# A change to a kernel

A Trainium2 kernel in Tile. Each change is traced through the code before it is run; then its result is given, and at the end why.

## The inputs

From the reference program:

~~~python
D_MODEL = 2048
BATCH = 1
SEQ = 512
DEPTH = 1
HEAD_DIM = 64
D_MIX = D_MODEL
SWA_HEADS = D_MIX // (2 * HEAD_DIM)
SWA_KV_HEADS = SWA_HEADS // 4
SB_HEADS = D_MIX // (2 * HEAD_DIM)
GQA_GROUP = SWA_HEADS // SWA_KV_HEADS
WINDOW = 128
BLOCK = 128
N_BUCKETS = 32
MAX_DISTANCE = 128
D_FF = 4 * D_MODEL
EPS = 1e-6
SWA_Q_W = SWA_HEADS * HEAD_DIM
SWA_KV_W = SWA_KV_HEADS * HEAD_DIM
SB_W = SB_HEADS * HEAD_DIM
D_IN = SWA_Q_W + 2 * SWA_KV_W + 3 * SB_W
D_CAT = SWA_Q_W + SB_W
kernel_name = "hymba_swa_sink_stickbreaking_sqrelu"
_drawn_inputs = setup_inputs
def setup_inputs(seed: int = 0) -> dict:
    key = jax.random.key(seed)
    ks = jax.random.split(key, 13)
    f32 = jnp.float32
    x = jax.random.normal(ks[0], (BATCH, SEQ, D_MODEL), f32)
    norm_attn_g = 1.0 + 0.02 * jax.random.normal(ks[1], (DEPTH, D_MODEL), f32)
    w_in = jax.random.normal(ks[2], (DEPTH, D_MODEL, D_IN), f32) * D_MODEL ** -0.5
    q_norm_g = 1.0 + 0.02 * jax.random.normal(ks[3], (DEPTH, HEAD_DIM), f32)
    k_norm_g = 1.0 + 0.02 * jax.random.normal(ks[4], (DEPTH, HEAD_DIM), f32)
    sinks = 0.5 * jax.random.normal(ks[5], (DEPTH, SWA_HEADS), f32)
    rel_bias = 0.5 * jax.random.normal(ks[6], (N_BUCKETS, SWA_HEADS), f32)
    swa_out_g = 1.0 + 0.02 * jax.random.normal(ks[7], (DEPTH, SWA_Q_W), f32)
    sb_out_g = 1.0 + 0.02 * jax.random.normal(ks[8], (DEPTH, SB_W), f32)
    w_out = jax.random.normal(ks[9], (DEPTH, D_CAT, D_MODEL), f32) * D_CAT ** -0.5
    norm_mlp_g = 1.0 + 0.02 * jax.random.normal(ks[10], (DEPTH, D_MODEL), f32)
    w_up = jax.random.normal(ks[11], (DEPTH, D_MODEL, D_FF), f32) * D_MODEL ** -0.5
    w_down = jax.random.normal(ks[12], (DEPTH, D_FF, D_MODEL), f32) * D_FF ** -0.5
    return {"x": x, "norm_attn_g": norm_attn_g, "w_in": w_in, "q_norm_g": q_norm_g,
            "k_norm_g": k_norm_g, "sinks": sinks, "rel_bias": rel_bias,
            "swa_out_g": swa_out_g, "sb_out_g": sb_out_g, "w_out": w_out,
            "norm_mlp_g": norm_mlp_g, "w_up": w_up, "w_down": w_down}
def setup_inputs(seed=0):
    import zlib
    import numpy as np
    out = dict(_drawn_inputs(seed))
    spreads = {}
    factors = {'q_norm_g': 4.68,
     'k_norm_g': 5.938,
     'sinks': 31.144,
     'swa_out_g': 76.833,
     'sb_out_g': 80.678,
     'norm_mlp_g': 14.3}
    for name, (base, spread) in spreads.items():
        noise = np.random.default_rng([zlib.crc32(name.encode()), seed]).standard_normal(out[name].shape)
        drawn = base * np.exp(spread * noise) if base else spread * noise
        out[name] = __import__('jax').numpy.asarray(drawn.astype(out[name].dtype))
    for name, factor in factors.items():
        out[name] = (out[name] * factor).astype(out[name].dtype)
    return out
~~~

## The kernel

This version passes the check below. Parts that the changes do not touch are left out, as marked.

~~~python
import math
from collections import deque
from contextlib import ExitStack
from functools import partial
import numpy as np
import concourse.bass as bass
import concourse.tile as tile
from concourse import mybir
from concourse._compat import with_exitstack
F32 = mybir.dt.float32
F32R = mybir.dt.float32r
AF = mybir.ActivationFunctionType
ALU = mybir.AluOpType
AX = mybir.AxisListType
PSUM = bass.MemoryType.PSUM
DRAM = bass.MemoryType.DRAM
P = 128
T = 512
NT = T // P
D = 2048
KD = D // P
DFF = 8192
DH = 64
NH = 16
NB = 32
QW, KVW, SBW = 1024, 256, 1024
O1, O2, O3, O4, O5 = QW, QW + KVW, QW + 2 * KVW, QW + 2 * KVW + SBW, QW + 2 * KVW + 2 * SBW
EPS = 1e-6
NEG = -1.0e30
RV = 384
LAG = 11
CHAIN = 3
LN_SCALE = 2.0 ** -44
def bias_select():
    max_exact = NB // 2
    d = np.arange(P)
    ratio = np.maximum(d, 1).astype(np.float32) / max_exact
    large = max_exact + (np.log(ratio) / math.log(128 / max_exact) * (NB - max_exact)).astype(np.int32)
    bucket = np.where(d < max_exact, d, np.minimum(large, NB - 1))
    e = np.zeros((NB + 1, RV), np.float32)
    for i in range(RV):
        dist = 255 - i
        if 0 <= dist < P:
            e[bucket[dist], i] = 1.0
        else:
            e[NB, i] = NEG
    return e
@with_exitstack
def hymba_layer(ctx: ExitStack, tc: tile.TileContext, x, norm_attn_g, w_in, q_norm_g, k_norm_g,
# ... lines 50 to 54 left out
    const = ctx.enter_context(tc.tile_pool(name="const", bufs=1))
    dram = ctx.enter_context(tc.tile_pool(name="dram", bufs=1, space=DRAM))
    wst = ctx.enter_context(tc.tile_pool(name="wst", bufs=4))
    whl = ctx.enter_context(tc.tile_pool(name="whl", bufs=4))
    sm = ctx.enter_context(tc.tile_pool(name="sm", bufs=4))
    pp = ctx.enter_context(tc.tile_pool(name="pp", bufs=4, space=PSUM))
    pa = ctx.enter_context(tc.tile_pool(name="pa", bufs=4, space=PSUM))
    odd, even, attn = ExitStack(), ExitStack(), ExitStack()
    big = {1: odd.enter_context(tc.tile_pool(name="big1", bufs=KD // 2)),
           0: even.enter_context(tc.tile_pool(name="big0", bufs=KD // 2))}
    edge = ctx.enter_context(tc.tile_pool(name="edge", bufs=1, side="right"))
    edge.tile([P, 120], F32, name="pad_right")
    once = attn.enter_context(tc.tile_pool(name="once", bufs=1, side="right"))
    qkp = attn.enter_context(tc.tile_pool(name="qkp", bufs=7, side="right"))
    vp = attn.enter_context(tc.tile_pool(name="vp", bufs=8, side="right"))
    wtp = attn.enter_context(tc.tile_pool(name="wtp", bufs=2, side="right"))
    wk = attn.enter_context(tc.tile_pool(name="wk", bufs=2, side="right"))
    def bank(name):
        return pa.tile([P, 512], F32, tag="pa", name=name)
    def split(st, hi, lo):
        cast = nc.scalar.copy(out=hi, in_=st)
        nc.vector.tensor_tensor(out=lo, in0=st, in1=hi.bitcast(F32), op=ALU.subtract)
        return cast
    def wchunk(load, name, perm=None):
        st = wst.tile([P, 2, 512], F32, tag="st", name=f"st_{name}")
        load(st)
        hi = whl.tile([P, 2, 512], F32R, tag="hi", name=f"hi_{name}")
        lo = whl.tile([P, 2, 512], F32R, tag="lo", name=f"lo_{name}")
        if perm is None:
            split(st, hi, lo)
        else:
# ... lines 86 to 90 left out
        return hi, lo
    last_in = [None]
    def cols(w, c0):
        v = w.rearrange("(k p) c -> p k c", p=P)
        def load(st, c):
            last_in[0] = nc.sync.dma_start(out=st, in_=v[:, 2 * c:2 * c + 2, c0:c0 + 512])
        return lambda c: partial(load, c=c)
    def mm3(ps, a, b, first, last):
        (ah, al), (bh, bl) = a, b
        nc.tensor.matmul(ps, ah, bh, start=first, stop=False)
        nc.tensor.matmul(ps, ah, bl, start=False, stop=False)
        nc.tensor.matmul(ps, al, bh, start=False, stop=last)
    ident = const.tile([P, P], F32, name="ident")
    nc.scalar.dma_start(out=ident, in_=eye)
    NG = 50
    gT = const.tile([P, NG], F32, name="gT")
    gin = wk.tile([16, P], F32, tag="wb", name="gin")
    nc.scalar.dma_start(out=gin, in_=norm_attn_g.rearrange("o (k p) -> (o k) p", p=P))
    xv = x.rearrange("(t p) c -> p t c", p=P)
    ss1 = const.tile([P, NT, 4], F32, name="ss1")
    hT = []
    kv_src = cols(w_in, O1)
    def xblock(n):
        xb = wtp.tile([P, NT, 512], F32, tag="wt", name=f"xb{n}")
        if n == 0:
            nc.sync.dma_start(out=xb[:, :, 0:256], in_=xv[:, :, 0:256])
            kv_parts.append(wchunk(kv_src(0), "kv0"))
            nc.sync.dma_start(out=xb[:, :, 256:512], in_=xv[:, :, 256:512])
        else:
            nc.sync.dma_start(out=xb, in_=xv[:, :, n * 512:(n + 1) * 512])
        return xb
    def xpose(n, xb):
        for kk in range(4):
            k = 4 * n + kk
            tr = bank(f"xt{k}")
            for t in range(NT):
                nc.tensor.transpose(tr[:, t * P:(t + 1) * P], xb[:, t, kk * P:(kk + 1) * P], ident)
            h = big[k % 2].tile([P, 2, T], F32R, tag="big", name=f"hT{k}")
            nc.scalar.mul(out=h[:, 0], in_=tr, mul=gT[:, k:k + 1])
            nc.vector.scalar_tensor_tensor(out=h[:, 1], in0=tr, scalar=gT[:, k:k + 1],
                                           in1=h[:, 0].bitcast(F32), op0=ALU.mult, op1=ALU.subtract)
            hT.append(h)
    def xsquares(n, xb):
        for t in range(NT):
            junk = wk.tile([P, 512], F32, tag="wd", name=f"jx{n}_{t}")
            nc.scalar.activation(out=junk, in_=xb[:, t], func=AF.Square, accum_out=ss1[:, t, n:n + 1])
    kv_parts = []
    gps = bank("gps")
    nc.tensor.transpose(gps[:, 0:16], gin, ident[0:16, 0:16])
    nc.vector.tensor_copy(out=gT[:, 0:16], in_=gps[:, 0:16])
    xbs = [xblock(0)]
    ps_kv = [pp.tile([P, 512], F32, tag="pp", name=f"ps_kv{m}") for m in range(4)]
    def kv_products(n, parts):
        for cc, (hi, lo) in enumerate(parts):
            for m in range(4):
                ms = slice(m * P, (m + 1) * P)
                for kk in range(2):
                    k = 4 * n + 2 * cc + kk
                    mm3(ps_kv[m], (hi[:, kk, ms], lo[:, kk, ms]), (hT[k][:, 0], hT[k][:, 1]), k == 0, k == KD - 1)
    for n in range(4):
        if n:
            kv_parts = [wchunk(kv_src(2 * n), f"kv{2 * n}")]
        if n + 1 < 4:
            xbs.append(xblock(n + 1))
        kv_parts.append(wchunk(kv_src(2 * n + 1), f"kv{2 * n + 1}"))
        xpose(n, xbs[n])
        if n + 1 < 4:
            kv_products(n, kv_parts)
        xsquares(n, xbs[n])
    graw = wk.tile([NG, P], F32, tag="wa", name="graw")
# ... lines 161 to 168 left out
    nc.tensor.transpose(gps2[:, 0:NG], graw, ident[0:NG, 0:NG])
    nc.vector.tensor_copy(out=gT[:, 16:NG], in_=gps2[:, 16:NG])
    nc.vector.tensor_scalar(out=gT[:, 48:49], in0=gT[:, 48:49], scalar1=0.125, scalar2=None, op0=ALU.mult)
    lnb = const.tile([P, 1], F32, name="lnb")
    nc.vector.memset(lnb, 0.5 * math.log(LN_SCALE))
    epsb = const.tile([P, 1], F32, name="epsb")
    nc.vector.memset(epsb, EPS * LN_SCALE)
    c15 = const.tile([P, 1], F32, name="c15")
    nc.vector.memset(c15, 1.5)
    ones2 = const.tile([P, 2], F32, name="ones2")
    nc.vector.memset(ones2, 1.0)
    bo32 = wk.tile([P, P], F32, tag="wb", name="bo32")
    nc.vector.memset(bo32, 0.0)
    for s in range(2):
        nc.vector.memset(bo32[s * DH:(s + 1) * DH, s * DH:(s + 1) * DH], 1.0 / DH)
    bo = const.tile([P, P], F32R, name="bo")
    nc.vector.tensor_copy(out=bo, in_=bo32)
    def rsqrt(ms, y, t1):
        nc.scalar.activation(out=y, in_=ms, func=AF.Ln, scale=LN_SCALE)
        nc.scalar.activation(out=y, in_=y, func=AF.Exp, scale=-0.5, bias=lnb)
        nc.scalar.square(out=t1, in_=y)
        nc.vector.tensor_tensor(out=t1, in0=ms, in1=t1, op=ALU.mult)
        nc.vector.tensor_scalar(out=t1, in0=t1, scalar1=-0.5, scalar2=1.5, op0=ALU.mult, op1=ALU.add)
        nc.vector.tensor_tensor(out=y, in0=y, in1=t1, op=ALU.mult)
    def rnorm(sums, n, r, name):
        ms = sm.tile([P, NT], F32, tag="ms", name=f"ms_{name}")
        t1 = sm.tile([P, NT], F32, tag="t1", name=f"t1_{name}")
        nc.vector.tensor_scalar(out=ms, in0=sums, scalar1=1.0 / n, scalar2=EPS, op0=ALU.mult, op1=ALU.add)
        rsqrt(ms, r, t1)
    def spread(r, dst, name):
        ps = bank(f"sp_{name}")
        for t in range(NT):
            nc.tensor.transpose(ps[:, t * P:(t + 1) * P], r[:, t:t + 1].broadcast_to([P, P]), ident)
        nc.vector.tensor_copy(out=dst, in_=ps)
    r1 = const.tile([P, NT], F32, name="r1")
    r1s = sm.tile([P, NT], F32, tag="rs", name="r1s")
    nc.vector.tensor_reduce(out=r1s, in_=ss1, axis=AX.X, op=ALU.add)
    rnorm(r1s, D, r1, "r1")
    rbc = once.tile([P, T], F32, name="rbc")
    spread(r1, rbc, "r1")
    kv_products(3, kv_parts)
    sel_sb = wk.tile([NB + 1, RV], F32, tag="wc", name="sel_sb")
    nc.scalar.dma_start(out=sel_sb, in_=sel)
    rb = const.tile([NB + 1, NH], F32, name="rb")
    nc.vector.memset(rb, 1.0)
    nc.scalar.dma_start(out=rb[0:NB], in_=rel_bias)
    sink = const.tile([P, NH], F32, name="sink")
# ... lines 216 to 218 left out
    rv = wk.tile([NH, RV], F32, tag="we", name="rv")
    nc.vector.tensor_copy(out=rv, in_=bps[0:NH, 0:RV])
    skew = dram.tile([NH, P, RV], F32, name="skew")
    nc.scalar.dma_start(out=skew, in_=rv.rearrange("h (o i) -> h o i", o=1).broadcast_to([NH, P, RV]))
    def bias_ap(h):
        a = skew[h]
        return bass.AP(tensor=a.tensor, offset=a.offset + P - 1, ap=[[RV - 1, P], [1, 2 * P]])
    chains, units, flight, clock = [], deque(), deque(), [0]
    def enqueue(pair_units):
        for u in pair_units:
            units.append((clock[0] + LAG, u))
    def pump():
        clock[0] += 1
        chains[:] = [g for g in chains if next(g, None) is not None]
        if clock[0] % 2:
            begun = bool(units) and units[0][0] <= clock[0]
            if begun:
                begin, end = units.popleft()[1]
                begin()
                flight.append(end)
            flight.append(None) if not begun and flight else None
        elif len(flight) > 1:
            end = flight.popleft()
            if flight[0] is None:
                flight.clear()
            end()
    def drain():
        while units or flight:
            pump()
    def group_T(src, name, evac, perm=None, after=None):
        ps, done = [pp.tile([P, 512], F32, tag="pp", name=f"ps_{name}{m}") for m in range(4)], []
        for c in range(KD // 2):
            hi, lo = wchunk(src(c), f"{name}{c}", perm)
            for m in range(4):
                ms = slice(m * P, (m + 1) * P)
                for kk in range(2):
                    k = 2 * c + kk
                    mm3(ps[m], (hi[:, kk, ms], lo[:, kk, ms]), (hT[k][:, 0], hT[k][:, 1]),
                        k == 0, k == KD - 1)
                if c == KD // 2 - 1:
                    done.append(evac(m, ps[m]))
                if m % 2:
                    pump()
# ... lines 262 to 264 left out
    def hilo(src, o):
        nc.scalar.copy(out=o[:, 0], in_=src)
        nc.gpsimd.tensor_tensor(out=o[:, 1], in0=src, in1=o[:, 0].bitcast(F32), op=ALU.subtract)
    def evacuated(ps, by, name):
        f = wk.tile([P, T], F32, tag="nf", bufs=4, name=f"f_{name}")
        nc.vector.scalar_tensor_tensor(out=f, in0=ps, scalar=by, in1=rbc, op0=ALU.mult, op1=ALU.mult)
        return f
    def normed(ps, gcol, name):
        qf = evacuated(ps, 1.0, name)
        o = qkp.tile([P, 2, T], F32R, tag="qk", name=f"hl_{name}")
        def chain():
            sq = wk.tile([P, T], F32, tag="wb", name=f"sq_{name}")
            nc.scalar.square(out=sq, in_=qf)
            sh = wk.tile([P, T], F32R, tag="wc", name=f"sh_{name}")
            nc.scalar.copy(out=sh, in_=sq)
            sl = wk.tile([P, T], F32R, tag="wd", name=f"sl_{name}")
            nc.vector.tensor_tensor(out=sl, in0=sq, in1=sh.bitcast(F32), op=ALU.subtract)
            for _ in range(CHAIN):
                yield True
            mp = bank(f"mp_{name}")
            nc.tensor.matmul(mp, bo, sh, start=True, stop=False)
            nc.tensor.matmul(mp, bo, sl, start=False, stop=True)
            y = wk.tile([P, T], F32, tag="wc", name=f"y_{name}")
            t1 = wk.tile([P, T], F32, tag="wd", name=f"qt_{name}")
            nc.scalar.activation(out=y, in_=mp, func=AF.Ln, scale=LN_SCALE, bias=epsb)
            nc.scalar.activation(out=y, in_=y, func=AF.Exp, scale=-0.5, bias=lnb)
            nc.scalar.square(out=t1, in_=y)
            nc.vector.scalar_tensor_tensor(out=t1, in0=mp, scalar=EPS, in1=t1, op0=ALU.add, op1=ALU.mult)
            nc.scalar.activation(out=t1, in_=t1, func=AF.Identity, scale=-0.5, bias=c15)
            nc.vector.scalar_tensor_tensor(out=qf, in0=qf, scalar=gT[:, gcol:gcol + 1], in1=y,
                                           op0=ALU.mult, op1=ALU.mult)
            nc.vector.tensor_tensor(out=qf, in0=qf, in1=t1, op=ALU.mult)
            hilo(qf, o)
        g = chain()
        next(g)
        chains.append(g)
        return o
    def scaled(ps, by, name):
        f = evacuated(ps, by, name)
        o = qkp.tile([P, 2, T], F32R, tag="qk", name=f"hl_{name}")
        hilo(f, o)
        return o
    oscr = dram.tile([2 * 8, P, T], F32, name="oscr")
    const.tile([P, 24], F32, name="pad_left")
    sm.tile([P, 32], F32, tag="pad", bufs=1, name="pad_small")
    S = [once.tile([P, T], F32, name=f"S{b}") for b in range(2)]
    def finish_o(av, branch, c, keep=False):
        if c == 0:
            nc.scalar.square(out=S[branch], in_=av)
        else:
            sq = wk.tile([P, T], F32, tag="we", name=f"osq{branch}_{c}")
            nc.scalar.square(out=sq, in_=av)
            nc.gpsimd.tensor_tensor(out=S[branch], in0=S[branch], in1=sq, op=ALU.add)
        if keep:
            return parts(av, branch, c)
        o = wk.tile([P, T], F32, tag="we", name=f"o{branch}_{c}")
        nc.scalar.copy(out=o, in_=av)
        nc.sync.dma_start(out=oscr[8 * branch + c], in_=o)
        return None
    def parts(src, branch, c):
        g = gT[:, 32 + 8 * branch + c:33 + 8 * branch + c]
        o = big[branch].tile([P, 2, T], F32R, tag="big", name=f"ohl{branch}_{c}")
        nc.scalar.mul(out=o[:, 0], in_=src, mul=g)
        nc.vector.scalar_tensor_tensor(out=o[:, 1], in0=src, scalar=g, in1=o[:, 0].bitcast(F32),
                                       op0=ALU.mult, op1=ALU.subtract)
        return o
    def fetch(branch, c):
        f = wk.tile([P, T], F32, tag="we", name=f"of{branch}_{c}")
        nc.sync.dma_start(out=f, in_=oscr[8 * branch + c])
        return parts(f, branch, c)
    def kv_evac(m, ps):
        if m < 2:
            return normed(ps, 49, f"k{m}")
        return evacuated(ps, 1.0, f"v{m}")
    kT0, kT1, vf0, vf1 = [kv_evac(m, ps_kv[m]) for m in range(4)]
    kT = [kT0, kT1]
    va = [vp.tile([P, KVW], F32, tag="v", name=f"va{t}") for t in range(NT)]
    def va_turn():
        yield True
        for t in range(NT):
            tr = bank(f"vt{t}")
            for m, f in enumerate((vf0, vf1)):
                nc.tensor.transpose(tr[:, m * P:(m + 1) * P], f[:, t * P:(t + 1) * P], ident)
            nc.vector.tensor_copy(out=va[t], in_=tr[:, 0:KVW])
    chains.append(va_turn())
    def swa_pair(g, m, q, turned):
        c = 4 * g + m
        k = kT[g]
        heads = (8 * g + m, 8 * g + m + 4)
        bias = []
        def load_bias():
            bias.append(wk.tile([P, 2, 2 * P], F32, tag="bias", bufs=4, name=f"bias{c}"))
            with tc.issue_after(last_in[0].ins):
                for s in range(2):
                    nc.sync.dma_start(out=bias[0][:, s], in_=bias_ap(heads[s]))
        prs_of = {}
        def scores(hf):
            sc = [bank(f"sc{c}_{hf}{s}") for s in range(2)]
            for nn in range(2):
                n = 2 * hf + nn
                k0 = max(n - 1, 0) * P
                o0 = nn * 256 if n else P
                for a, b in ((0, 0), (0, 1), (1, 0)):
                    for s in range(2):
                        rows = slice(s * DH, (s + 1) * DH)
                        nc.tensor.matmul(sc[s][:, o0:o0 + 256], q[rows, a, n * P:(n + 1) * P],
                                         k[rows, b, k0:k0 + 256],
                                         start=(a == 0 and b == 0), stop=(a == 1))
            return sc
        def softmax(hf, sc):
            prs = []
            bt = bias[0]
            for s in range(2):
                h = heads[s]
                pr = wk.tile([P, 2, 256], F32, tag=("wa", "wb")[s], name=f"pr{c}_{hf}{s}")
                scv = sc[s].rearrange("p (n k) -> p n k", n=2)
                if hf == 0:
                    nc.gpsimd.memset(pr[:, 0, 0:P], NEG)
                    nc.vector.tensor_tensor(out=pr[:, 0, P:], in0=scv[:, 0, P:], in1=bt[:, s, P:], op=ALU.add)
                    nc.vector.tensor_tensor(out=pr[:, 1], in0=scv[:, 1], in1=bt[:, s], op=ALU.add)
                else:
                    nc.vector.tensor_tensor(out=pr, in0=scv,
                                            in1=bt[:, s:s + 1].broadcast_to([P, 2, 256]), op=ALU.add)
                mx = sm.tile([P, 2], F32, tag="mx", name=f"mx{c}_{hf}{s}")
                nc.vector.tensor_reduce(out=mx, in_=pr, axis=AX.X, op=ALU.max)
                nm = sm.tile([P, 2], F32, tag="nm", name=f"nm{c}_{hf}{s}")
                nc.vector.tensor_scalar(out=nm, in0=mx, scalar1=sink[:, h:h + 1], scalar2=-1.0,
                                        op0=ALU.max, op1=ALU.mult)
                den = sm.tile([P, 2], F32, tag="den", name=f"den{c}_{hf}{s}")
                es = sm.tile([P, 2], F32, tag="es", name=f"es{c}_{hf}{s}")
                for nn in range(2):
                    nc.scalar.activation(out=pr[:, nn], in_=pr[:, nn], func=AF.Exp, bias=nm[:, nn:nn + 1],
                                         accum_out=den[:, nn:nn + 1])
                nc.scalar.activation(out=es, in_=nm, func=AF.Exp, bias=sink[:, h:h + 1])
                nc.vector.tensor_tensor(out=den, in0=den, in1=es, op=ALU.add)
                nc.vector.reciprocal(out=den, in_=den)
                for nn in range(2):
                    nc.gpsimd.tensor_scalar(out=pr[:, nn], in0=pr[:, nn], scalar1=den[:, nn:nn + 1],
                                            scalar2=1.0, op0=ALU.mult, op1=ALU.mult)
                prs.append(pr)
            return prs
        def turn(hf, prs):
            b0 = 1 if hf == 0 else 0
            f0 = 0 if hf == 0 else 3 * P
            for s in range(2):
                tr = bank(f"ptr{c}_{hf}{s}")
                prf = prs[s].rearrange("p n k -> p (n k)")
                for b in range(b0, 4):
                    nc.tensor.transpose(tr[:, b * P:(b + 1) * P], prf[:, b * P:(b + 1) * P], ident)
                nc.vector.tensor_copy(out=turned[m][:, s, f0:f0 + (4 - b0) * P], in_=tr[:, b0 * P:])
        def begin(hf):
            if hf == 0:
                load_bias()
            prs_of[hf] = softmax(hf, scores(hf))
        def end(hf):
            if hf == 0:
                turned[m] = wtp.tile([P, 2, 7 * P], F32, tag="wt", name=f"pt{c}")
            turn(hf, prs_of.pop(hf))
            if hf == 0 or m % 2 == 0:
                return
            for s in range(2):
                kv = slice((2 * g + s) * DH, (2 * g + s + 1) * DH)
                av = bank(f"av{c}_{s}")
                for j in (0, 2, 1, 3):
                    n = min(256, T - j * P)
                    for r in range(2):
                        nc.tensor.matmul(av[r * DH:(r + 1) * DH, j * P:j * P + n], va[j][:, kv],
                                         turned[m - 1 + r][:, s, j * 256:j * 256 + n],
                                         start=(j == 0), stop=(j == 3))
                finish_o(av, 0, 4 * g + 2 * s + m // 2)
        return [(partial(begin, hf), partial(end, hf)) for hf in range(2)]
    qperm = (lambda st: st.rearrange("p (s m d) -> p m s d", s=2, m=4, d=DH),
             lambda st: st.rearrange("p (m s d) -> p m s d", s=2, m=4, d=DH))
    for g in range(2):
        qs = group_T(cols(w_in, 512 * g), f"qa{g}_", lambda m, ps, g=g: normed(ps, 48, f"q{g}{m}"), perm=qperm)
        turned = {}
        for m in range(4):
            enqueue(swa_pair(g, m, qs[m], turned))
    def v_group(o):
        ps = [pp.tile([P, 512], F32, tag="pp", name=f"ps_v{o}{t}") for t in range(NT)]
        src = cols(w_in, O5 + 512 * o)
        vs = []
        for c in range(KD // 2):
            hi, lo = wchunk(src(c), f"v{o}_{c}")
            for t in range(NT):
# ... lines 450 to 453 left out
                if c == KD // 2 - 1:
                    v = vp.tile([P, 512], F32, tag="v", name=f"v{o}_{t}")
                    nc.scalar.mul(out=v, in_=ps[t], mul=r1[:, t:t + 1])
                    vs.append(v)
                if t % 2:
                    pump()
        return vs
    def sb_pair(c, q, k, vs, keep):
        wt, ws_of = [], {}
        def scores(i):
            wn = max((i + 1) * P, 256)
            sc = [bank(f"z{c}_{i}{s}") for s in range(2)]
            for a, b in ((0, 0), (0, 1), (1, 0)):
                for s in range(2):
                    rows = slice(s * DH, (s + 1) * DH)
                    nc.tensor.matmul(sc[s][:, 0:wn], q[rows, a, i * P:(i + 1) * P], k[rows, b, 0:wn],
                                     start=(a == 0 and b == 0), stop=(a == 1))
            return sc
        def weights(i, sc):
            w = (i + 1) * P
            dg = slice(i * P, (i + 1) * P)
            ws = []
            for s in range(2):
                z = sc[s][:, 0:w]
                a = wk.tile([P, 512], F32, tag=("wa", "wc")[s], name=f"a{c}_{i}{s}")[:, 0:w]
                b = wk.tile([P, 512], F32, tag=("wb", "wd")[s], name=f"b{c}_{i}{s}")[:, 0:w]
                nc.scalar.copy(out=b, in_=z)
                nc.scalar.activation(out=a, in_=z, func=AF.Abs)
                nc.scalar.activation(out=a, in_=a, func=AF.Exp, scale=-1.0)
                nc.scalar.activation(out=a, in_=a, func=AF.Ln, bias=1.0)
                nc.vector.scalar_tensor_tensor(out=a, in0=z, scalar=0.0, in1=a, op0=ALU.max, op1=ALU.add)
                nc.gpsimd.affine_select(out=a[:, dg], in_=a[:, dg], pattern=[[-1, P]], compare_op=ALU.is_gt,
                                        fill=0.0, base=0, channel_multiplier=1)
                nc.vector.tensor_tensor_scan(out=a[:, ::-1], data0=ones2[:, 0:1].broadcast_to([P, w]),
                                             data1=a[:, ::-1], initial=0.0, op0=ALU.mult, op1=ALU.add)
                nc.vector.tensor_tensor(out=b, in0=b, in1=a, op=ALU.subtract)
                nc.gpsimd.affine_select(out=b[:, dg], in_=b[:, dg], pattern=[[-1, P]], compare_op=ALU.is_gt,
                                        fill=NEG, base=0, channel_multiplier=1)
                nc.scalar.activation(out=b, in_=b, func=AF.Exp)
                ws.append(b)
            return ws
        def turn(i, ws):
            w = (i + 1) * P
            for s in range(2):
                tr = bank(f"wtr{c}_{i}{s}")
                for j in range(i + 1):
                    nc.tensor.transpose(tr[:, j * P:(j + 1) * P], ws[s][:, j * P:(j + 1) * P], ident)
                nc.vector.tensor_copy(out=wt[s][:, 0:i + 1, i * P:w],
                                      in_=tr[:, 0:w].rearrange("p (j q) -> p j q", q=P))
        def begin(i):
            ws_of[i] = weights(i, scores(i))
        def end(i):
            if i == 0:
                wt.extend(wtp.tile([P, 4, 512], F32, tag="wt", name=f"wt{c}_{s}") for s in range(2))
            turn(i, ws_of.pop(i))
            if i < 3:
                return
            av = bank(f"bv{c}")
            cc = c % 4
            for j in range(4):
                for s in range(2):
                    nc.tensor.matmul(av[s * DH:(s + 1) * DH, j * P:],
                                     vs[j][:, (2 * cc + s) * DH:(2 * cc + s + 1) * DH],
                                     wt[s][:, j, j * P:], start=(j == 0), stop=(j == 3))
            o = finish_o(av, 1, c, keep)
            if o is not None:
                ohl[1, c] = o
        return [(partial(begin, i), partial(end, i)) for i in range(4)]
    ohl = {}
    def fetch_a(c):
        if c:
            ohl[0, c - 1] = fetch(0, c - 1)
    qkv = w_in[:, O3:O5].rearrange("(k p) (s c) -> p k s c", p=P, s=2)
    for o in range(2):
        vs = v_group(o)
        for hq in range(2):
            qd = 2 * o + hq
            def src(c, qd=qd):
                def load(st):
                    for kk in range(2):
                        nc.sync.dma_start(out=st[:, kk].rearrange("p (s c) -> p s c", s=2),
                                          in_=qkv[:, 2 * c + kk, :, qd * 256:(qd + 1) * 256])
                return load
            q0, q1, k0, k1 = group_T(src, f"qk{qd}_",
                                     lambda m, ps, qd=qd: scaled(ps, 0.125 if m < 2 else 1.0, f"b{qd}{m}"),
                                     after=fetch_a if qd == 3 else None)
            for pr, (q, k) in enumerate(((q0, k0), (q1, k1))):
                c = 2 * qd + pr
                enqueue(sb_pair(c, q, k, vs, keep=(qd == 3)))
    def branch_scale(b):
        ps = bank(f"rs{b}")
        for t in range(NT):
            nc.tensor.matmul(ps[:, 2 * t:2 * t + 2], S[b][:, t * P:(t + 1) * P], ones2, start=True, stop=True)
        r = const.tile([P, NT], F32, name=f"rb{b}")
        rnorm(ps[:, 0:2 * NT].rearrange("p (t o) -> p t o", o=2)[:, :, 0], QW, r, f"b{b}")
        return r
    wo = w_out.rearrange("(k p) n -> p k n", p=P)
    ascr = dram.tile([4, P, NT, 512], F32, name="ascr")
    def out_group(b, n, evac, ahead=None, between=None, within=None):
        ps = [pp.tile([P, 512], F32, tag="pp", name=f"ps_o{b}{n}{t}") for t in range(NT)]
        for c2 in range(4):
            def load(st, c2=c2):
                nc.sync.dma_start(out=st, in_=wo[:, 8 * b + 2 * c2:8 * b + 2 * c2 + 2, n * 512:(n + 1) * 512])
            hi, lo = wchunk(load, f"o{b}{n}{c2}")
            if ahead:
                ahead(c2)
            for t in range(NT):
                ts = slice(t * P, (t + 1) * P)
# ... lines 562 to 567 left out
                if t % 2:
                    pump()
                if within and (c2, t) == (1, 1):
                    within()
            if between and c2 in (1, 2):
                between(c2 - 1)
    def fetch_two(b):
        def ahead(c2):
            for c in (2 * c2, 2 * c2 + 1):
                if (b, c) not in ohl:
                    ohl[b, c] = fetch(b, c)
        return ahead
    rs, xs_of = {}, {}
    def evac_a(n, t, ps):
        xs = xs_of.pop(t)
        nc.vector.scalar_tensor_tensor(out=xs, in0=ps, scalar=rs[0][:, t:t + 1], in1=xs, op0=ALU.mult, op1=ALU.add)
        nc.sync.dma_start(out=ascr[n, :, t], in_=xs)
    def ahead_a(n, fetching):
        def ahead(c2):
            if fetching:
                fetching(c2)
            if c2 == 2:
                for t in range(NT):
                    xs_of[t] = wk.tile([P, 512], F32, tag="bias", bufs=4, name=f"xs{n}{t}")
                    nc.sync.dma_start(out=xs_of[t], in_=xv[:, t, n * 512:(n + 1) * 512])
        return ahead
    def scale_a():
        rs[0] = branch_scale(0)
    for n in range(4):
        out_group(0, n, evac_a, within=scale_a if n == 0 else None, ahead=ahead_a(n, fetch_two(0) if n == 0 else fetch_two(1) if n == 3 else None))
    drain()
    even.close()
    HP = T // 2
    KP = KD // 2
    G = DFF // 256
    x2scr = dram.tile([4, P, NT, 512], F32, name="x2scr")
    ss2 = const.tile([P, NT, 4], F32, name="ss2")
    rp = const.tile([P, NT], F32, name="rp")
# ... lines 606 to 609 left out
    def begin_b(c2):
        if c2 == 1:
            rs[1] = branch_scale(1)
            attn.close()
            for k in range(6):
                hp[k] = mlp.enter_context(tc.tile_pool(name=f"h2_{k}", bufs=1, side="right"))
            pools["sp"] = mlp.enter_context(tc.tile_pool(name="sp", bufs=2, side="right"))
            pools["xw"] = tail.enter_context(tc.tile_pool(name="xw", bufs=4, side="right"))
    h2 = {}
    xts = {}
    def evac_b(n, t, ps):
        xt = pools["xw"].tile([P, 512], F32, tag="xt", name=f"x2_{n}{t}")
# ... lines 622 to 624 left out
        xs = pools["xw"].tile([P, 512], F32, tag="xs", bufs=5, name=f"xs2_{n}{t}")
        nc.scalar.activation(out=xs, in_=xt, func=AF.Square, accum_out=ss2[:, t, n:n + 1])
        xts[n, t] = xt, xs
        if n == 0:
            if t < NT - 1:
                return
            ms = sm.tile([P, NT], F32, tag="ms", name="ms_rp")
# ... lines 632 to 639 left out
    def turn_x2(n, kk, banks):
        k = 2 * n + kk
        hq = (pools["aba"] if k == KP - 1 else pools["xw"]).tile([P, 8, HP], F32, tag="a" if k == KP - 1 else "hq",
                                                                 bufs=1, name=f"hq{k}")
        trs, gains = [], [gT[:, 16 + 2 * k + r:17 + 2 * k + r] for r in range(2)]
        for r in range(2):
            tr = banks.tile([P, 512], F32, tag="pa" if banks is pa else "pp", name=f"x2t{k}{r}")
            c0 = (2 * kk + r) * P
            for t in range(NT):
                nc.tensor.transpose(tr[:, t * P:(t + 1) * P], xts[n, t][:, c0:c0 + P], ident)
            trs.append(tr.rearrange("p (b t) -> p b t", b=2))
            nc.scalar.mul(out=hq[:, 1:3] if r else hq[:, 0::7], in_=trs[r], mul=gains[r])
        hi = hp[k].tile([P, 7, HP], F32R, name=f"h2h{k}", tag=f"h{k}")
        lo = hp[k].tile([P, 7, HP], F32R, name=f"h2l{k}", tag=f"l{k}")
# ... lines 654 to 658 left out
    wu = w_up.rearrange("(k p) c -> p k c", p=P)
    raws, sums, parts_u, last_sum = {}, {}, {}, [None]
    def u_load(i):
        if i < G * KP // 2:
            g, c = divmod(i, KP // 2)
            st = wst.tile([P, 4, 256], F32, tag="st", name=f"st_u{i}")
            nc.sync.dma_start(out=st, in_=wu[:, 4 * c:4 * c + 4, g * 256:(g + 1) * 256])
            raws[i] = st.rearrange("p (a k) (r c) -> p a (k r) c", a=2, r=2)
    def u_sums(i):
        if i < G * KP // 2:
            w = raws[i]
            s_ = pools["sp"].tile([P, 2, 4, P], F32, tag="s", name=f"s_u{i}")
            for o, a, b, op in ((s_[:, :, 0], w[:, :, 0], w[:, :, 2], ALU.add),
                                (s_[:, :, 2], w[:, :, 1], w[:, :, 0], ALU.subtract),
                                (s_[:, :, 1], s_[:, :, 0], w[:, :, 1], ALU.subtract),
                                (s_[:, :, 3], w[:, :, 3], s_[:, :, 1], ALU.subtract)):
                last_sum[0] = nc.gpsimd.tensor_tensor(out=o, in0=a, in1=b, op=op)
            sums[i] = s_
    def u_split(i):
        if i < G * KP:
            w = raws[i // 2][:, i % 2]
            hi = whl.tile([P, 7, P], F32R, tag="hi", name=f"hi_u{i}")
            lo = whl.tile([P, 7, P], F32R, tag="lo", name=f"lo_u{i}")
            parts_u[i] = hi, lo
            s_ = sums[i // 2][:, i % 2]
            split(w[:, 1:4], hi[:, 0:3], lo[:, 0:3])
            split(s_, hi[:, 3:7], lo[:, 3:7])
    U_PRODUCTS = ((0, 0, 0, 0), (2, 1, 1, 0), (1, 6, 3, 1), (3, 3, 2, 0), (5, 5, 2, 1), (4, 4, 1, 1), (6, 2, 3, 0))
    def u_products(i, ps):
        g, k = divmod(i, KP)
        (wh, wl), (hh, hl) = parts_u.pop(i), h2[k]
        begun = set()
        for a, b, n, half in U_PRODUCTS:
            o = ps[n][:, half * HP:(half + 1) * HP]
            first = k == 0 and n not in begun
            begun.add(n)
            nc.tensor.matmul(o, wh[:, a], hh[:, b], start=first, stop=False, skip_group_check=True)
            nc.tensor.matmul(o, wh[:, a], hl[:, b], start=False, stop=False, skip_group_check=True)
            nc.tensor.matmul(o, wl[:, a], hh[:, b], start=False, stop=(k == KP - 1), skip_group_check=True)
    ac = [dram.tile([7, P, 2, 4, HP], F32, name=f"ac{c}") for c in range(G // 4)]
    def u_finish(g, ps, ew):
        w, x_, y, z = [b.rearrange("p (h t) -> p h t", h=2) for b in ps]
        p1 = ew.tile([P, HP], F32, tag="p1", name=f"p1_{g}")
        e = ew.tile([P, 5, HP], F32, tag="e", name=f"e{g}")
        u = ew.tile([P, 2, HP], F32, tag="u", name=f"u{g}")
# ... lines 704 to 724 left out
        ah = ew.tile([P, 7, HP], F32R, tag="ah", name=f"ah{g}")
        al = ew.tile([P, 7, HP], F32R, tag="al", name=f"al{g}")
# ... lines 727 to 736 left out
    def u_step(i, ps, finishing):
        if i % 2 == 0:
            u_load(i // 2 + 4)
            u_sums(i // 2 + 2)
        u_split(i + 2)
        u_products(i, ps)
        if finishing is not None:
            next(finishing, None)
    def u_begin(c2):
        if c2 == 3:
            for i in range(4):
                u_load(i)
            u_sums(0)
            u_split(0)
            u_sums(1)
    for n in range(4):
        out_group(1, n, evac_b, ahead={0: begin_b, 3: u_begin}.get(n),
                  between=None if n == 0 else lambda kk, n=n: turn_x2(n - 1, kk, pa))
    u_split(1)
    odd.close()
    rwa = ctx.enter_context(tc.tile_pool(name="rwa", bufs=2))
    aba = pools["aba"] = ctx.enter_context(tc.tile_pool(name="aba", bufs=1))
    hp[6] = hp[7] = ctx.enter_context(tc.tile_pool(name="h67", bufs=1))
    def u_banks(g):
        pool, tag = ((pa, "pa"), (pp, "pp"))[g % 2]
        return [pool.tile([P, 512], F32, tag=tag, name=f"ps_u{g}{m}") for m in range(4)]
    ps = u_banks(0)
    for i in range(KP):
        if i in (1, 2):
            turn_x2(3, i - 1, pp)
        u_step(i, ps, None)
    q2 = const.tile([P, NT], F32, name="q2")
    t2 = const.tile([P, NT], F32, name="t2")
    nc.vector.tensor_reduce(out=q2, in_=ss2, axis=AX.X, op=ALU.add)
    nc.vector.tensor_scalar(out=t2, in0=q2, scalar1=1.0 / D, scalar2=EPS, op0=ALU.mult, op1=ALU.add)
    for _ in range(2):
# ... lines 773 to 776 left out
    ew = left.enter_context(tc.tile_pool(name="ew", bufs=1))
    NC = G // 4
    wd = w_down.rearrange("(g r p) n -> r p g n", r=2, p=P)
    raw, tsum, act, parts_d = {}, {}, {}, {}
    last_cast = [None]
    def d_products(cj):
        if cj:
            return (("P1", 0, "B11", 0, False), ("P5", 3, "T1", 2, False), ("P7", 5, "T3", 3, False),
                    ("P6", 4, "T2", 1, False), ("P2", 1, "B21", 0, True), ("P3", 6, "B22", 2, True),
                    ("P4", 2, "T4", 3, True))
        return (("P1", 0, "B11", 0, False), ("P3", 6, "B22", 1, False), ("P2", 1, "B21", 0, True),
                ("P5", 3, "T1", 2, False), ("P7", 5, "T3", 3, False), ("P6", 4, "T2", 1, False),
                ("P4", 2, "T4", 3, True))
    ORDER = [p[1] for p in d_products(1)]
    def d_load(cj, r):
        if cj < 2 * NC:
            c, j = divmod(cj, 2)
            for h in range(2):
                pool = rwa if (4 * cj + 2 * r + h) % 6 < 2 else rwb
                st = pool.tile([P, 2, 1024], F32, tag="rw", name=f"st_d{cj}{r}{h}")
                nc.sync.dma_start(out=st, in_=wd[1 - r, :, 4 * c + 2 * h:4 * c + 2 * h + 2,
                                                 j * 1024:(j + 1) * 1024])
                for n in range(2):
                    raw[cj, f"B{r + 1}{n + 1}", h] = st[:, :, n * 512:(n + 1) * 512]
    def d_act(c, i):
        if c < NC:
            if (c, i) not in act:
                act[c, i] = (aba if i == ORDER[0] else abb).tile([P, 2, 4, HP], F32R, tag="a", name=f"ad{c}{i}")
            nc.sync.dma_start(out=act[c, i].bitcast(F32), in_=ac[c][i])
    def d_sum(cj, name):
        if cj < 2 * NC:
            a, b = {"T1": ("B12", "B11"), "T2": ("B22", "T1"), "T3": ("B22", "B12"), "T4": ("B21", "T2")}[name]
            for h in range(2):
                pool, tag = (t3, "t3") if name == "T3" else (wst, "st")
                o = pool.tile([P, 2, 512], F32, tag=tag, name=f"{name}_{cj}{h}")
                nc.gpsimd.tensor_tensor(out=o, in0=raw[cj, a, h], in1=raw[cj, b, h], op=ALU.subtract)
                raw[cj, name, h] = o
    def d_split(q):
        if q < 14 * NC and (q, 0) not in parts_d:
            cj, s = divmod(q, 7)
            for h in range(2):
                hi = whl.tile([P, 2, 512], F32R, tag="hi", name=f"hi_d{q}{h}")
                lo = whl.tile([P, 2, 512], F32R, tag="lo", name=f"lo_d{q}{h}")
                last_cast[0] = split(raw[cj, d_products(cj)[s][2], h], hi, lo)
                parts_d[q, h] = hi, lo
    def d_take(q, banks):
        cj, s = divmod(q, 7)
        c, j = divmod(cj, 2)
        name, _, _, b, _ = d_products(cj)[s]
        last = c == NC - 1
        def column(n, tt, i):
            return 2 * j + n, 2 * i + tt
        def done(o, n, t):
            nc.sync.dma_start(out=out[t * P:(t + 1) * P, n * 512:(n + 1) * 512], in_=o)
        def onto(o, n, t):
            xt = x2p.tile([P, 512], F32, tag="x2", name=f"x2r{n}{t}")
            nc.sync.dma_start(out=xt, in_=x2scr[n, :, t])
            nc.vector.scalar_tensor_tensor(out=o, in0=xt, scalar=t2[:, t:t + 1], in1=o, op0=ALU.mult, op1=ALU.add)
        target = {"P1": "U2", "P6": "U2", "P5": "C22", "P7": "C22", "P2": "C11", "P3": "C12", "P4": "C21"}[name]
        n_, i_ = {"U2": (0, 0), "C22": (1, 1), "C11": (0, 0), "C12": (1, 0), "C21": (0, 1)}[target]
        for tt in range(2):
            o, ps = sums_d[target, j, tt], banks[b][tt]
            n, t = column(n_, tt, i_)
            if c == 0 and name not in ("P7", "P6"):
                nc.scalar.copy(out=o, in_=ps)
                if cj == 0 and name == "P5":
                    o = sums_d["C12", 0, tt]
                    nc.vector.tensor_tensor(out=o, in0=o, in1=ps, op=ALU.add)
            elif last and (name == "P2" or j and name in ("P3", "P4")):
                nc.vector.scalar_tensor_tensor(out=o, in0=ps, scalar=q2[:, t:t + 1], in1=o,
                                               op0=ALU.mult, op1=ALU.add)
# ... lines 848 to 854 left out
        for tt in range(2):
            if name == "P1":
                o = sums_d["C11", j, tt]
                nc.scalar.mul(out=o, in_=o, mul=q2[:, tt:tt + 1])
            if name == "P6" and j:
                d_last("C21", 1, tt, nc.gpsimd)
        if name == "P6" and j:
            for target in ("C12", "C22"):
                for tt in range(2):
                    d_last(target, 1, tt, nc.gpsimd, last_cast[0])
    def d_last(target, j, tt, by, behind=None):
        n_, i_ = {"C22": (1, 1), "C12": (1, 0), "C21": (0, 1)}[target]
        o, n, t = sums_d[target, j, tt], 2 * j + n_, 2 * i_ + tt
        by.tensor_tensor(out=o, in0=o, in1=sums_d["U2", j, tt], op=ALU.add)
        with tc.issue_after(behind.ins) if behind is not None else ExitStack():
            nc.scalar.mul(out=o, in_=o, mul=q2[:, t:t + 1])
        if not j or target == "C22":
            nc.sync.dma_start(out=out[t * P:(t + 1) * P, n * 512:(n + 1) * 512], in_=o)
    for g in range(1, G):
        finishing = u_finish(g - 1, ps, ew)
        ps = u_banks(g)
        for k in range(KP):
            if g == G - 1:
                if k == 1:
                    d_load(0, 0)
                    d_act(0, ORDER[0])
                elif k == 6:
                    d_split(0)
            u_step(g * KP + k, ps, finishing)
    finishing = u_finish(G - 1, ps, ew)
    mlp.close()
    rwb = ctx.enter_context(tc.tile_pool(name="rwb", bufs=4, side="right", reuse_waits="tile"))
    t3 = ctx.enter_context(tc.tile_pool(name="t3", bufs=2, side="right", reuse_waits="tile"))
    abb = ctx.enter_context(tc.tile_pool(name="abb", bufs=6, side="right", reuse_waits="tile"))
    sums_d = {}
    acc0 = [hp[6].tile([P, 3, 512], F32, tag=tag, name=f"acc_{tag}") for tag in ("h6", "l6", "h7", "l7")]
    for i, n in enumerate(("U2", "C12", "C22", "C11", "C21")):
        for tt in range(2):
            sums_d[n, 0, tt] = acc0[(2 * i + tt) // 3][:, (2 * i + tt) % 3]
    before = None
    for cj in range(2 * NC):
        c, j = divmod(cj, 2)
        if cj == 0:
            d_load(0, 1)
            for i in ORDER[1:]:
                act[0, i] = abb.tile([P, 2, 4, HP], F32R, tag="a", name=f"ad0{i}")
# ... lines 901 to 903 left out
        for s, (name, ai, _, b, more) in enumerate(d_products(cj)):
            q = 7 * cj + s
            late = cj == 0
            if cj == 0 and s == 0:
                with tc.issue_after(last_sum[0].ins):
                    d_sum(cj, "T1")
            if s == 0:
                d_load(cj + 1, 0)
            if s == late:
                d_sum(cj, "T3")
            elif s == 1 + late:
                d_sum(cj, "T2")
            elif s == 3 + late:
                d_sum(cj, "T4")
            elif s == 5:
                d_sum(cj + 1, "T1")
            if s == 2:
                d_load(cj + 1, 1)
            if j == 1 and s:
                d_act(c + 1, ORDER[s - 1])
            elif j == 0 and c and s == 0:
                d_act(c, ORDER[6])
            d_split(q + 1)
            if cj == 2 * NC - 1 and s == 4:
                d_split(q + 2)
            if before is not None:
                d_take(*before)
            if cj == 2 * NC - 1 and s >= 5:
                for target in (("C22", "C12"), ("C21",))[s - 5]:
                    for tt in range(2):
                        d_last(target, 0, tt, nc.vector)
            if q < 2:
                for _ in range((4, 3)[q]):
                    next(finishing, None)
            if not more:
                pool, tag = ((pa, "pa"), (pp, "pp"))[b // 2]
                banks[b] = [pool.tile([P, 512], F32, tag=tag, name=f"ps_d{q}{tt}") for tt in range(2)]
            a = act[c, ai]
            at_end = q == 14 * NC - 1
            for h, tt in sorted(((h, tt) for h in range(2) for tt in range(2)), key=lambda x: x[::-1] if at_end else x):
# ... lines 944 to 946 left out
                for kk in range(2):
                    al, ar = a[:, 0, 2 * h + kk, ts], a[:, 1, 2 * h + kk, ts]
                    first, end = h == 0 and kk == 0 and not more, h == 1 and kk == 1
                    nc.tensor.matmul(o, al, bh[:, kk], start=first, stop=False, skip_group_check=True)
                    nc.tensor.matmul(o, al, bl[:, kk], start=False, stop=False, skip_group_check=True)
                    nc.tensor.matmul(o, ar, bh[:, kk], start=False, stop=end, skip_group_check=True)
            before = q, banks
            if q == 2:
# ... lines 955 to 957 left out
                acc = ctx.enter_context(tc.tile_pool(name="acc", bufs=1, reuse_waits="tile"))
                x2p = ctx.enter_context(tc.tile_pool(name="x2p", bufs=4, reuse_waits="tile"))
                sums_d |= {(n, 1, tt): acc.tile([P, 512], F32, name=f"{n}_1{tt}")
                           for n in ("U2", "C22", "C11", "C12", "C21") for tt in range(2)}
    d_take(*before)
_INS = ['x', 'norm_attn_g', 'w_in', 'q_norm_g', 'k_norm_g', 'sinks', 'rel_bias', 'swa_out_g', 'sb_out_g',
        'w_out', 'norm_mlp_g', 'w_up', 'w_down']
def kernel(**inputs):
# ... lines 966 to 972 left out
    for name, a in given.items():
        arrays[f"in_{name}"] = a
        args.append(nc.dram_tensor(f"in_{name}", a.shape, mybir.dt.from_np(a.dtype), kind="ExternalInput").ap())
    args.append(nc.dram_tensor("out_0", (1, T, D), F32, kind="ExternalOutput").ap())
# ... lines 977 to 981 left out
~~~

## The check

Each version is built for the chip and then run in the instruction-level simulator with its race detector on. The run must end, and the outputs must be finite and agree with the reference within bounds. A version can fail by a data race, a semaphore race, a deadlock, NaN or inf, wrong values, a read of memory that it has not written, or a refusal by the build. The simulator fills memory that was never written with NaN and refuses most reads of bytes that still belong to an earlier tile. Tile gives a tile its slot at its first write; tiles of one tag take their slots in the order in which the code first writes them, while other ready work may be reordered; a deadlock over slots is found when the kernel is built.

## Change 1, to the kernel above

~~~diff
--- before.py
+++ after.py
@@ -30,6 +30,7 @@
 RV = 384
 LAG = 11
 CHAIN = 3
+DEEP = 2
 LN_SCALE = 2.0 ** -44
 def bias_select():
     max_exact = NB // 2
@@ -104,7 +105,7 @@
     nc.scalar.dma_start(out=ident, in_=eye)
     NG = 50
     gT = const.tile([P, NG], F32, name="gT")
-    gin = wk.tile([16, P], F32, tag="wb", name="gin")
+    gin = wk.tile([16, P], F32, tag="wb", bufs=3, name="gin")
     nc.scalar.dma_start(out=gin, in_=norm_attn_g.rearrange("o (k p) -> (o k) p", p=P))
     xv = x.rearrange("(t p) c -> p t c", p=P)
     ss1 = const.tile([P, NT, 4], F32, name="ss1")
@@ -132,7 +133,7 @@
             hT.append(h)
     def xsquares(n, xb):
         for t in range(NT):
-            junk = wk.tile([P, 512], F32, tag="wd", name=f"jx{n}_{t}")
+            junk = wk.tile([P, 512], F32, tag="wd", bufs=3, name=f"jx{n}_{t}")
             nc.scalar.activation(out=junk, in_=xb[:, t], func=AF.Square, accum_out=ss1[:, t, n:n + 1])
     kv_parts = []
     gps = bank("gps")
@@ -177,7 +178,7 @@
     nc.vector.memset(c15, 1.5)
     ones2 = const.tile([P, 2], F32, name="ones2")
     nc.vector.memset(ones2, 1.0)
-    bo32 = wk.tile([P, P], F32, tag="wb", name="bo32")
+    bo32 = wk.tile([P, P], F32, tag="wb", bufs=3, name="bo32")
     nc.vector.memset(bo32, 0.0)
     for s in range(2):
         nc.vector.memset(bo32[s * DH:(s + 1) * DH, s * DH:(s + 1) * DH], 1.0 / DH)
@@ -237,7 +238,7 @@
                 begin()
                 flight.append(end)
             flight.append(None) if not begun and flight else None
-        elif len(flight) > 1:
+        elif len(flight) > DEEP:
             end = flight.popleft()
             if flight[0] is None:
                 flight.clear()
@@ -273,11 +274,11 @@
         qf = evacuated(ps, 1.0, name)
         o = qkp.tile([P, 2, T], F32R, tag="qk", name=f"hl_{name}")
         def chain():
-            sq = wk.tile([P, T], F32, tag="wb", name=f"sq_{name}")
+            sq = wk.tile([P, T], F32, tag="wb", bufs=3, name=f"sq_{name}")
             nc.scalar.square(out=sq, in_=qf)
             sh = wk.tile([P, T], F32R, tag="wc", name=f"sh_{name}")
             nc.scalar.copy(out=sh, in_=sq)
-            sl = wk.tile([P, T], F32R, tag="wd", name=f"sl_{name}")
+            sl = wk.tile([P, T], F32R, tag="wd", bufs=3, name=f"sl_{name}")
             nc.vector.tensor_tensor(out=sl, in0=sq, in1=sh.bitcast(F32), op=ALU.subtract)
             for _ in range(CHAIN):
                 yield True
@@ -285,7 +286,7 @@
             nc.tensor.matmul(mp, bo, sh, start=True, stop=False)
             nc.tensor.matmul(mp, bo, sl, start=False, stop=True)
             y = wk.tile([P, T], F32, tag="wc", name=f"y_{name}")
-            t1 = wk.tile([P, T], F32, tag="wd", name=f"qt_{name}")
+            t1 = wk.tile([P, T], F32, tag="wd", bufs=3, name=f"qt_{name}")
             nc.scalar.activation(out=y, in_=mp, func=AF.Ln, scale=LN_SCALE, bias=epsb)
             nc.scalar.activation(out=y, in_=y, func=AF.Exp, scale=-0.5, bias=lnb)
             nc.scalar.square(out=t1, in_=y)
@@ -376,7 +377,7 @@
             bt = bias[0]
             for s in range(2):
                 h = heads[s]
-                pr = wk.tile([P, 2, 256], F32, tag=("wa", "wb")[s], name=f"pr{c}_{hf}{s}")
+                pr = wk.tile([P, 2, 256], F32, tag=("wb", "wd")[s], bufs=3, name=f"pr{c}_{hf}{s}")
                 scv = sc[s].rearrange("p (n k) -> p n k", n=2)
                 if hf == 0:
                     nc.gpsimd.memset(pr[:, 0, 0:P], NEG)
@@ -476,7 +477,7 @@
             for s in range(2):
                 z = sc[s][:, 0:w]
                 a = wk.tile([P, 512], F32, tag=("wa", "wc")[s], name=f"a{c}_{i}{s}")[:, 0:w]
-                b = wk.tile([P, 512], F32, tag=("wb", "wd")[s], name=f"b{c}_{i}{s}")[:, 0:w]
+                b = wk.tile([P, 512], F32, tag=("wb", "wd")[s], bufs=3, name=f"b{c}_{i}{s}")[:, 0:w]
                 nc.scalar.copy(out=b, in_=z)
                 nc.scalar.activation(out=a, in_=z, func=AF.Abs)
                 nc.scalar.activation(out=a, in_=a, func=AF.Exp, scale=-1.0)
~~~

### Trace

1. The diff, hunk by hunk.
 - `DEEP = 2` is a new constant.
 - `gin`: tag "wb" gets `bufs=3`.
 - `junk`: tag "wd" gets `bufs=3`.
 - `bo32`: "wb", `bufs=3`.
 - `pump`: the test for retiring an end becomes `len(flight) > DEEP` instead of `> 1`.
 - `sq` ("wb") and `sl` ("wd") in `normed`: `bufs=3`.
 - `t1` in `normed` ("wd"): `bufs=3`.
 - `pr` in `softmax`: tags move from ("wa", "wb") to ("wb", "wd"), three slots each.
 - `b` in `weights`: same tags ("wb", "wd"), three slots.
 - Tags "wa" and "wc" stay at the pool's 2, and the PSUM tag "pa" stays at 4 banks.

2. `gin`, `junk`, `bo32`: every printed user of "wb" and "wd" now says `bufs=3`, so the count is uniform. These tiles are all used up before the first unit begins. Growth is two 2 KiB slots per partition; the pool total cannot be formed, because neighbouring lines are left out. Nothing follows from these hunks alone.

3. `pump`: can an end be lost? With DEEP = 2 a flight [e1, None, e2] would pop e1, see `flight[0] is None`, and clear e2 away. That needs a gap of one odd tick between units.
 - `group_T` and `v_group` give 8 × 2 = 16 pumps each; `out_group` gives 4 × 2 = 8.
 - g=0 ends at clock 16: 8 units due 27, begun at 27, 29, ..., 41. g=1 ends at 32: due 43, which is exactly the next odd tick, running to 57.
 - Then 59 adds None, 60 pops, 61 adds None, 62 pops the last and clears. qd=0 is enqueued at 64, due 75.
 - qd=0 and qd=1 run 75..89 and 91..105; qd=2 and qd=3 run 123..137 and 139..153.
 Every None comes after the last begun unit of its run, so no end is dropped.

4. Lifetime of `pr` with the new depth. Begins: u0 at 27, u1 at 29, u2 at 31, u3 at 33. Ends: at 28 and 30 the length is 1 and 2, so nothing pops; e0 pops at 32, e1 at 34, e2 at 36. In units alone, three `pr` per tag are live at the worst moment, and each tag has three slots. But "wb" and "wd" are shared with the chains of `normed`, so the overlap with g=1's chains must be counted.

5. Order of code around ticks 31 to 34. In the last c of g=1, `done.append(evac(m, ps[m]))` runs before `if m % 2: pump()`. Thus: evac q10, evac q11, pump 31 (u2 begins), evac q12, evac q13, pump 32 (e0), pump 33, pump 34. Each chain stops at its first yield inside `next(g)`; q10 and q11 reach the yields 2 and 3 at pumps 31 and 32, and go on at 33. q12 and q13 go on at 34. `chains` is advanced before `begin` or `end` in a pump. First writes per tag:
 - "wd": pr0, pr1, sl10, sl11, pr2, sl12, sl13, t10, t11, pr3, t12, t13.
 - "wb": pr0, pr1, sq10, sq11, pr2, sq12, sq13, pr3.
 - "wc" (2 slots): sh10, sh11, sh12, sh13, y10, y11, y12, y13.
 - "pa" (4 banks): sc2 ×2, ptr0 ×2, mp10, mp11, sc3 ×2, mp12, mp13, ptr1 ×2.

6. Does it move as far as sl11? "wd" holds pr0, pr1, sl10, so sl11 waits. `turn` of e0 comes later in the code, but other ready work may be reordered. sc2 takes two banks freed by earlier scores, ptr0 the other two; e0 completes and frees pr0 in both tags. sl11 takes that "wd" slot. This wait resolves.

7. Onward. The ptr0 banks are freed by the copies into `turned`; mp10 and mp11 get banks. `nc.tensor.matmul(mp, bo, sl, ...)` for mp10 releases sl10 and sh10, so pr2's "wd" tile is written and sc2's banks come free. mp11 releases sl11 and sh11, so sh12 and sl12 are written, and sh13 takes the other "wc" slot. sq12 is freed and sq13 takes its "wb" slot. State now:
 - "wd": pr1, pr2, sl12.
 - "wb": pr1, pr2, sq13.
 - "wc": sh12, sh13.

8. sl13 is next in "wd". Who can free a slot? sl12 goes with the mp12 matmul, pr1 with e1's `turn`, pr2 with e2. All need "pa" banks. mp12 comes after sc3 in that tag, and ptr1 after mp13.

9. Who holds the four banks? mp10 and mp11 hold two: mp is still read by `nc.scalar.activation(out=y, in_=mp, ...)` and by the later `scalar_tensor_tensor(out=t1, in0=mp, ...)`. y10 needs "wc", held by sh12 and sh13, which mp12 and mp13 would release; t10 needs "wd" and stands behind sl13. sc3 holds the other two. They are released by the adds that write pr3. u3 is m=1, hf=1, so both adds write `pr` directly. pr3's first tile needs "wb": its slots are pr1, pr2 (both awaiting their ends) and sq13, which `nc.vector.tensor_tensor(out=sl, in0=sq, ...)` of sl13 must still read. pr3's second tile stands in "wd" behind t11.

10. The cycle: sl13 waits for mp12 or e1; both wait for a bank; mp10 and mp11 wait for y and t1, behind sh12/sh13 and sl13; sc3 waits for pr3, behind sq13, which waits for sl13. Can another accessor break it? e1's inputs are ready, but ptr1 is behind mp12 and mp13 in the bank order. Reordering engine work does not help, since every blocked first write lacks a slot.

11. A check of this counting on the earlier depth: e1 ended at 32, and "wd" held only chain tiles, so sl12 and sl13 followed mp10 and mp11 directly. sq13 was then freed, pr3 written, sc3's banks released, and mp12 ran. There the same model gives no cycle, so the extra `pr` in "wd" and the later end make the difference.

12. Remaining places. `b` in `weights` has three slots per tag against three units in flight, and no `normed` chains run then. `vp`: the last end using `va` is at 62, before v_group(1) writes at about 95. `wtp` sees ends in the same order as before. No further fault appears. Lines left out of `group_T` are not relied on.

13. Weighing: no lost end and no value change was found; the slot cycle at ticks 31 to 34 involves tags "wd", "wb", "wc" and "pa" and does not depend on timing. The forecast is a deadlock over slots, which should be found while the kernel is built.

Verdict before the run: it deadlocks (chance of passing: 6 in 100).

### Result

The version deadlocked.

~~~text
DeadlockException: Deadlock detected!
Tile bias5_2222 (needed by I-2223, InstDMACopy from kernel.py::360) is waiting for a slot of tag 'bias' of pool 'wk' (bufs=4); all of that tag's slots are held by bias1_1370, bias2_1626, bias3_1832, bias4_2010.
Tile pr1_10_1526 (needed by I-1527, InstTensorTensor from kernel.py::387) is waiting for a slot of tag 'wb' of pool 'wk' (bufs=3); all of that tag's slots are held by pr0_10_1290, pr1_00_1387, sq_q13_1445.
Tile sl_q13_1449 (needed by I-1450, InstTensorTensor from kernel.py::282) is waiting for a slot of tag 'wd' of pool 'wk' (bufs=3); all of that tag's slots are held by pr0_11_1305, pr1_01_1404, sl_q12_1434.
Tile mp_q12_1568 (needed by I-1569, InstMatmult from kernel.py::286) is waiting for a slot of tag 'pa' of pool 'pa' (bufs=4); all of that tag's slots are held by mp_q10_1484, mp_q11_1498, sc1_10_1512, sc1_11_1513.
Tile y_q10_1487 (needed by I-1489, InstActivation from kernel.py::290) is waiting for a slot of tag 'wc' of pool 'wk' (bufs=2); all of that tag's slots are held by sh_q12_1432, sh_q13_1447.
Tile f_b00_2909 (needed by I-2910, InstTensorScalarPtr from kernel.py::271) is waiting for a slot of tag 'nf' of pool 'wk' (bufs=4); all of that tag's slots are held by f_q10_1346, f_q11_1361, f_q12_1427, f_q13_1442.
Tile ps_qk1_0_2947 (needed by I-2958, InstMatmult from kernel.py::101) is waiting for a slot of tag 'pp' of pool 'pp' (bufs=4); all of that tag's slots are held by ps_qk0_0_2300, ps_qk0_1_2301, ps_qk0_2_2302, ps_qk0_3_2303.
Tile hi_qk1_4_3078 (needed by I-3080, InstTensorCopy from kernel.py::76) is waiting for a slot of tag 'hi' of pool 'whl' (bufs=4); all of that tag's slots are held by hi_qk1_0_2954, hi_qk1_1_2985, hi_qk1_2_3016, hi_qk1_3_3047.
Tile st_v1_0_3339 (needed by I-3340, InstDMACopy from kernel.py::97) is waiting for a slot of tag 'st' of pool 'wst' (bufs=4); all of that tag's slots are held by st_qk1_4_3075, st_qk1_5_3106, st_qk1_6_3173, st_qk1_7_3240.
[cut]
~~~

## Trying a fix

Step 10's cycle: sl_q13 lacks the "wd" slots of pr0_11, pr1_01 and sl_q12, while mp_q12, pr1_10 and y_q10 lack "pa", "wb" and "wc". Moving `pr` into "wd" set it off; its third slot belongs in "wa", and `b` can follow it there.

~~~diff
--- before.py
+++ after.py
@@ -134,5 +134,5 @@
     def xsquares(n, xb):
         for t in range(NT):
-            junk = wk.tile([P, 512], F32, tag="wd", bufs=3, name=f"jx{n}_{t}")
+            junk = wk.tile([P, 512], F32, tag="wd", name=f"jx{n}_{t}")
             nc.scalar.activation(out=junk, in_=xb[:, t], func=AF.Square, accum_out=ss1[:, t, n:n + 1])
     kv_parts = []
@@ -159,5 +159,5 @@
             kv_products(n, kv_parts)
         xsquares(n, xbs[n])
-    graw = wk.tile([NG, P], F32, tag="wa", name="graw")
+    graw = wk.tile([NG, P], F32, tag="wa", bufs=3, name="graw")
     nc.vector.memset(graw[0:16], 0.0)
     nc.scalar.dma_start(out=graw[16:32], in_=norm_mlp_g.rearrange("o (k p) -> (o k) p", p=P))
@@ -279,5 +279,5 @@
             sh = wk.tile([P, T], F32R, tag="wc", name=f"sh_{name}")
             nc.scalar.copy(out=sh, in_=sq)
-            sl = wk.tile([P, T], F32R, tag="wd", bufs=3, name=f"sl_{name}")
+            sl = wk.tile([P, T], F32R, tag="wd", name=f"sl_{name}")
             nc.vector.tensor_tensor(out=sl, in0=sq, in1=sh.bitcast(F32), op=ALU.subtract)
             for _ in range(CHAIN):
@@ -287,5 +287,5 @@
             nc.tensor.matmul(mp, bo, sl, start=False, stop=True)
             y = wk.tile([P, T], F32, tag="wc", name=f"y_{name}")
-            t1 = wk.tile([P, T], F32, tag="wd", bufs=3, name=f"qt_{name}")
+            t1 = wk.tile([P, T], F32, tag="wd", name=f"qt_{name}")
             nc.scalar.activation(out=y, in_=mp, func=AF.Ln, scale=LN_SCALE, bias=epsb)
             nc.scalar.activation(out=y, in_=y, func=AF.Exp, scale=-0.5, bias=lnb)
@@ -378,5 +378,5 @@
             for s in range(2):
                 h = heads[s]
-                pr = wk.tile([P, 2, 256], F32, tag=("wb", "wd")[s], bufs=3, name=f"pr{c}_{hf}{s}")
+                pr = wk.tile([P, 2, 256], F32, tag=("wa", "wb")[s], bufs=3, name=f"pr{c}_{hf}{s}")
                 scv = sc[s].rearrange("p (n k) -> p n k", n=2)
                 if hf == 0:
@@ -477,6 +477,6 @@
             for s in range(2):
                 z = sc[s][:, 0:w]
-                a = wk.tile([P, 512], F32, tag=("wa", "wc")[s], name=f"a{c}_{i}{s}")[:, 0:w]
-                b = wk.tile([P, 512], F32, tag=("wb", "wd")[s], bufs=3, name=f"b{c}_{i}{s}")[:, 0:w]
+                a = wk.tile([P, 512], F32, tag=("wc", "wd")[s], name=f"a{c}_{i}{s}")[:, 0:w]
+                b = wk.tile([P, 512], F32, tag=("wa", "wb")[s], bufs=3, name=f"b{c}_{i}{s}")[:, 0:w]
                 nc.scalar.copy(out=b, in_=z)
                 nc.scalar.activation(out=a, in_=z, func=AF.Abs)
~~~

With "wd" left to the chains, sl_q12 and sl_q13 follow the products of q10 and q11; sq_q13 is freed, pr1_1 is written, and sc1's banks go to mp_q12 and mp_q13. `DEEP` stays 2, with three slots for `pr` and `b`. The four tags still total ten slots, as in the failing version, but whether that fits beside the other pools is unproved. A later slot cycle is the other risk; passing is likelier. Chance of passing: 77 in 100.

The patched version passed the check.

The pass shows that the patch as a whole, which takes `pr` out of "wd", cures the fault with `DEEP = 2` kept, and that the ten slots fit; it was not run on a chip. The patch gives up the third "wd" slot and the change's tags for `pr` and `b`; `a` moves to "wc" and "wd", still two slots each. It adds no explicit order. No run tested the `pr` hunk apart from the `b` and `a` hunks.

## Why change 1 failed

The rule that decides the case is in the check text: a tile takes its slot at its first write, and tiles of one tag take slots in code order. A ring of such waits cannot be reordered away.

Before the change, `tag=("wa", "wb")[s]` kept `pr` out of "wd". The slots there belonged to `normed`'s chains, so each chain's product released what the next needed. The second unit's end at clock 32 also came ahead of the q12 and q13 matmuls.

On a chip. The build stops while the instructions are being ordered, so no program exists and nothing reaches a chip.

The trace in hindsight. The forecast was right.

Steps 7 to 10 decided it, and the result settles that no reordering breaks the ring (step 10). Step 5's pump order, 31 to 34, recounts.

Step 2's open pool total is settled by the patched version, whose four tags hold the same ten slots as the failing one. Step 11 names two differences, the extra `pr` in "wd" and the later end. The patched version keeps the later end and passes, so with three slots for `pr` the later end alone is not enough for the ring. Step 12's three slots for `b` stand there too, in "wa" and "wb".

To carry over. When a change keeps a tile live longer or moves it into a tag that another staged helper shares, list the first writes of every tag involved in code order at the ticks where the two overlap, and follow each full tag to the accessor that must release it, PSUM banks included.
